# A change to a kernel

A Trainium2 kernel in Tile for eight cores. Each change is traced through the code before it is run; then its result is given, and at the end why.

## The inputs

From the reference program:

~~~python
D_MODEL = 1024
BATCH = 1
SEQ = 1024
DEPTH = 2
GRID_W = 64
CTX_LEN = 256
EPS = 1e-6
DN_HEADS = 4
DN_DK = 128
DN_DV = 128
DN_CHUNK = 64
DN_CONV_W = 3
QK_W = DN_HEADS * DN_DK
V_W = DN_HEADS * DN_DV
QKV_W = 2 * QK_W + V_W
POOL_WINDOWS = (2, 4, 8, 16)
POOL_GROUP = D_MODEL // 8
POOL_WIDTH = len(POOL_WINDOWS) * POOL_GROUP
MIX_WIDTH = V_W + POOL_WIDTH
EVEN_IN = QKV_W + V_W + 4 * DN_HEADS + POOL_WIDTH
SC_CONV_W = 3
N_EXPERTS = 16
D_EXPERT = D_MODEL // 2
EC_CAPACITY_FACTOR = 2
N_EVEN = (DEPTH + 1) // 2
N_ODD = DEPTH // 2
kernel_name = "hybrid_dit_deltanet_pool_shortconv_ecmoe"
_drawn_inputs = setup_float32
def setup_float32(seed: int = 0) -> dict:
    key = jax.random.key(0)
    ks = jax.random.split(key, 24)
    f32 = jnp.float32
    D = D_MODEL
    nrm = lambda k, shape, s: jax.random.normal(k, shape, f32) * s
    dt = jnp.exp(jax.random.uniform(ks[10], (N_EVEN, 2, DN_HEADS), f32, math.log(1e-3), math.log(1e-1)))
    return {
        "x": nrm(ks[0], (BATCH, SEQ, D), 1.0),
        "c": nrm(ks[1], (BATCH, D), 1.0),
        "ctx": nrm(ks[2], (BATCH, CTX_LEN, D), 1.0),
        "c_ctx": nrm(ks[3], (D,), 1.0),
        "ada_w": nrm(ks[4], (DEPTH, D, 6 * D), 0.5 * D ** -0.5),
        "ada_b": nrm(ks[5], (DEPTH, 6 * D), 0.02),
        "norm_mix": 1.0 + nrm(ks[6], (DEPTH, D), 0.02),
        "norm_ffn": 1.0 + nrm(ks[7], (DEPTH, D), 0.02),
        "norm_final": 1.0 + nrm(ks[8], (D,), 0.02),
        "ev_w_in": nrm(ks[9], (N_EVEN, D, EVEN_IN), D ** -0.5),
        "dn_conv": nrm(ks[11], (N_EVEN, DN_CONV_W, QKV_W), DN_CONV_W ** -0.5),
        "dn_a_log": jnp.log(jax.random.uniform(ks[12], (N_EVEN, 2, DN_HEADS), f32, 1.0, 16.0)),
        "dn_dt_bias": dt + jnp.log(-jnp.expm1(-dt)),
        "dn_norm": 1.0 + nrm(ks[13], (N_EVEN, DN_DV), 0.02),
        "pool_w": nrm(ks[14], (N_EVEN, len(POOL_WINDOWS), POOL_GROUP, POOL_GROUP), POOL_GROUP ** -0.5),
        "pool_scale": 1.0 + nrm(ks[15], (N_EVEN, POOL_WIDTH), 0.1),
        "ev_w_out": nrm(ks[16], (N_EVEN, MIX_WIDTH, D), MIX_WIDTH ** -0.5),
        "sc_w_in": nrm(ks[17], (N_ODD, D, 3 * D), D ** -0.5),
        "sc_conv": nrm(ks[18], (N_ODD, SC_CONV_W, D), SC_CONV_W ** -0.5),
        "sc_w_out": nrm(ks[19], (N_ODD, D, D), D ** -0.5),
        "router": nrm(ks[20], (DEPTH, D, N_EXPERTS), D ** -0.5),
        "w_gate": nrm(ks[21], (DEPTH, N_EXPERTS, D, D_EXPERT), D ** -0.5),
        "w_up": nrm(ks[22], (DEPTH, N_EXPERTS, D, D_EXPERT), D ** -0.5),
        "w_down": nrm(ks[23], (DEPTH, N_EXPERTS, D_EXPERT, D), D_EXPERT ** -0.5),
    }
def setup_float32(seed=0):
    import zlib
    import numpy as np
    out = dict(_drawn_inputs(seed))
    spreads = {}
    factors = {'ctx': 6.469,
     'c_ctx': 8.0,
     'norm_mix': 3.894,
     'norm_ffn': 6.113,
     'norm_final': 3.005,
     'dn_norm': 8.0}
    for name, (base, spread) in spreads.items():
        noise = np.random.default_rng([zlib.crc32(name.encode()), seed]).standard_normal(out[name].shape)
        drawn = base * np.exp(spread * noise) if base else spread * noise
        out[name] = __import__('jax').numpy.asarray(drawn.astype(out[name].dtype))
    for name, factor in factors.items():
        out[name] = (out[name] * factor).astype(out[name].dtype)
    return out
def setup_inputs():
    return {k: jnp.asarray(v).astype(jnp.bfloat16) for k, v in setup_float32(0).items()}
~~~

## The kernel

This version passes the check below. Parts that the changes do not touch are left out, as marked.

~~~python
from contextlib import ExitStack
import numpy as np
import concourse.bass as bass
from concourse import mybir
from concourse.libnrt import PhysicalAddress, get_dma_mask_from_physical, logical_to_physical_core_id
F32 = mybir.dt.float32
BF = mybir.dt.bfloat16
F16 = mybir.dt.float16
AF = mybir.ActivationFunctionType
ALU = mybir.AluOpType
AX = mybir.AxisListType
RG = [list(range(8))]
EPS = 1e-6
C8 = ("core_a", "core_b", "hbm")
def input_shard_spec():
    return {
        "ada_w": (None, C8, None),
        "c": (None, C8),
        "c_ctx": (C8,),
        "dn_a_log": (None, "hbm", ("core_a", "core_b")),
        "dn_dt_bias": (None, "hbm", ("core_a", "core_b")),
        "w_gate": (None, C8, None, None),
        "w_up": (None, C8, None, None),
        "w_down": (None, C8, None, None),
    }
def dbg(tc, name, ap):
    pass
# ... lines 28 to 53 left out
def kernel(tc, ins, outs):
    import ml_dtypes
    nc = tc.nc
    V, S, G, T, Y = nc.vector, nc.scalar, nc.gpsimd, nc.tensor, nc.sync
# ... lines 58 to 68 left out
    dr_s = S.partition_id() % 2
    def gather(dst, src, pat, kind="repeat"):
        with tc.collective(replica_groups=RG, shared_outs=[dst], sems=1) as cc:
            inc = cc.remote_dma_broadcast_einops(dst, src, remote_sem=cc.sems[0], **{kind: pat})
            cc.wait_inc(cc.sems[0], inc, acquire=[dst])
    def after(a, b):
        tc.add_manual_dep(a.ins, b.ins.name, mybir.DependencyInfo(mybir.DependencyClass.NoSync, mybir.DependencyReason.DATA), reason="order")
# ... lines 76 to 78 left out
    def ps(dt=F32, n=512):
        return psp.tile([128, n], dt, name="ps", tag="ps")
# ... lines 81 to 87 left out
    cc2 = pp.tile([128, 2], BF, name="cc2")
    Y.dma_start(out=cc2[:, 0:1], in_=ins["c"][0:1, :].rearrange("o p -> p o"))
    Y.dma_start(out=cc2[:, 1:2], in_=ins["c_ctx"][:].rearrange("(p o) -> p o", o=1))
    adaw = pj.tile([128, 6144], BF, name="adaw", tag="adaw")
    Y.dma_start(out=adaw[:, 0:2048], in_=ins["ada_w"][0, :, 0:2048])
    cst = pp.tile([128, 12 * 128], BF, name="cst")
    G.dma_start(out=cst[:], in_=c_b16[:, :])
    rowsA = pp.tile([128, 128], BF, name="rowsA")
# ... lines 96 to 98 left out
    wq = pj.tile([128, 8, 386], BF, name="wq")
    wi = ins["ev_w_in"][0].rearrange("(k p) c -> p k c", p=128)
    wg16 = pj.tile([128, 8, 16], BF, name="wg16")
    Y.dma_start(out=wg16[:], in_=wi[:, :, 2048:2064])
    perm = pp.tile([128, 128], BF, name="perm")
    Y.dma_start(out=perm[:], in_=c_perm[bass.ds(dr, 1), :, :].rearrange("o p c -> (o p) c"))
    xts = []
    def loadx(c):
        if c < 2:
            b = c + dr * (1 - 2 * c)
            src = ins["ctx"][0, bass.ds(b * 128, 128), :]
        else:
            b = (c - 2) + dr * (7 - 2 * (c - 2))
            src = ins["x"][0, bass.ds(b * 128, 128), :]
        xtc = pj.tile([128, 1024], BF, name="xt", tag="xt", bufs=6)
        xts.append(xtc)
        Y.dma_start(out=xtc[:], in_=src)
    for c in range(5):
        loadx(c)
    rowsB = pp.tile([38, 128], BF, name="rowsB")
# ... lines 119 to 127 left out
    ab = pp.tile([128, 2], BF, name="ab")
# ... lines 129 to 134 left out
    identf = pp.tile([128, 128], F32, name="identf")
    G.tensor_copy(identf[:], identb)
    ident16 = pp.tile([128, 128], F16, name="ident16")
    G.tensor_copy(ident16[:], identb)
    rev16 = pp.tile([128, 128], F16, name="rev16")
    G.tensor_copy(rev16[:], cst[:, 384:512])
    triuf = pp.tile([128, 128], F32, name="triuf")
    G.tensor_copy(triuf[:], cst[:, 128:256])
    permf = pp.tile([128, 128], F32, name="permf")
    G.tensor_copy(permf[:], perm[:])
    onesb = pp.tile([128, 128], BF, name="onesb")
    V.memset(onesb[:], 1.0)
    ones16 = pp.tile([128, 128], F16, name="ones16")
    V.memset(ones16[:], 1.0)
    onesf = pp.tile([128, 128], F32, name="onesf")
    V.memset(onesf[:], 1.0)
    nhalf = pp.tile([128, 16], F32, name="nhalf")
    V.memset(nhalf[:], -0.5)
    epsc = pp.tile([128, 1], F32, name="epsc")
    V.memset(epsc[:], EPS)
    phalf = pp.tile([128, 16], F32, name="phalf")
    V.memset(phalf[:], 0.5)
    iorf = pp.tile([128, 128], F32, name="iorf")
    G.iota(iorf[:], [[1, 128]], base=0, channel_multiplier=0, allow_small_or_imprecise_dtypes=True)
    tinyu = pp.tile([128, 128], F32, name="tinyu")
    G.tensor_scalar(tinyu[:], striub, 1e-37, 1.0, op0=ALU.mult, op1=ALU.mult)
    iorow = pp.tile([128, 128], F16, name="iorow")
    G.tensor_copy(iorow[:], iorf[:])
    def rsq(dst, src, scale):
        n = src.shape[1]
        t = pp.tile([128, 16], F32, name="rsqt", tag="rsqt", bufs=4)
        V.tensor_scalar(t[:, 0:n], src, scale, EPS, op0=ALU.mult, op1=ALU.add)
        G.tensor_tensor(out=dst, in0=t[:, 0:n], in1=nhalf[:, 0:n], op=ALU.pow)
    adA = pp.tile([128, 16, 2], F32, name="adA")
    adAr = pp.tile([128, 8, 32], F32, name="adAr")
    colA = pp.tile([128, 128], F32, name="colA")
    colB = pp.tile([128, 38], F32, name="colB")
    colB16 = pp.tile([128, 33], F16, name="colB16")
    colBb = pp.tile([128, 33], BF, name="colBb")
    mdA = pp.tile([128, 16, 2], F32, name="mdA")
    mixT = mp.tile([128, 8, 128], F16, name="mixT")
    sz = mp.tile([128, 512], F32, name="sz")
    QH = mp.tile([128, 1280], F16, name="QH")
    KH = mp.tile([128, 1280], F16, name="KH")
    VH = mp.tile([128, 1280], F16, name="VH")
    rstdx = mp.tile([128, 10], F32, name="rstdx")
    gatec = mp.tile([128, 10, 2], F32, name="gatec")
    DU = mp.tile([128, 10, 128], F32, name="DU")
    qdE = mp.tile([128, 10, 128], F16, name="qdE")
    h16 = mp.tile([128, 8, 128], F16, name="h16")
    wx = pj.tile([128, 8, 386], F16, name="wx")
    wc = pj.tile([128, 8, 386], F16, name="wc", tag="wc")
    bh = pj.tile([128, 8, 4], BF, name="bh")
    xT = pj.tile([128, 8, 1280], BF, name="xT")
    ssx = pj.tile([128, 10], F32, name="ssx")
    rb = pj.tile([128, 1280], F32, name="rb", tag="rb")
    rsh = pj.tile([128, 2, 10], BF, name="rsh")
    up = cv.tile([128, 3, 1284], F16, name="up")
    dg = cv.tile([128, 9, 128], F16, name="dg")
    bcv = cv.tile([128, 3, 2], F32, name="bcv")
    scd = pp.tile([128, 24, 128], BF, name="scd")
    sm = lambda nm: mp.tile([128, 10], F32, name=nm)
    v3 = lambda p, n: p[:, 0:128 * n].rearrange("p (c t) -> p c t", t=128)
    groups = [(0, 256, wc, 1), (256, 512, wx, 259), (768, 512, wx, 771)]
    csh = pp.tile([128, 4], BF, name="csh")
    def ada_part(w, j0, j1, dst, nv):
        p = ps()
        for j in range(j0, j1):
            T.matmul(p[:, 4 * (j - j0):4 * (j - j0) + 4], lhsT=w[:, 128 * j:128 * j + 128], rhs=csh[:], start=True, stop=True)
        n = j1 - j0
        m1 = pp.tile([128, 48, 4], F32, name="adam", tag="adam", bufs=2)
        V.tensor_copy(m1[:, 0:n, :], p[:, 0:4 * n].rearrange("p (a b) -> p a b", b=4))
        V.tensor_add(dst, m1[:, 0:n, 0:nv], m1[:, 0:n, 2:2 + nv])
    def AB(sc, sh, nrm, nm):
        a = pp.tile([128, 8], F32, name=nm + "a")
        V.scalar_tensor_tensor(a[:], sc, 1.0, nrm, op0=ALU.add, op1=ALU.mult)
        return a, sh
    def xsq(c):
        jk = pj.tile([128, 1024], BF, name="jk", tag="jk", bufs=1)
        S.activation(jk[:], xts[c][:], AF.Square, accum_out=ssx[:, c:c + 1])
    def xtr(c):
        p = ps(BF, 1024)
        for k in range(8):
            T.transpose(p[:, 128 * k:128 * k + 128], xts[c][:, 128 * k:128 * k + 128], perm[:])
        V.tensor_copy(xT[:, :, 128 * c:128 * c + 128], p[:].rearrange("p (k t) -> p k t", k=8))
    def rstds(c0, n):
        sl = slice(c0, c0 + n)
        rsq(rstdx[:, sl], ssx[:, sl], 1.0 / 1024)
        V.tensor_copy(rsh[:, 0, sl], rstdx[:, sl])
        V.tensor_sub(rsh[:, 1, sl], rstdx[:, sl], rsh[:, 0, sl])
    def rbrow(c0, n):
        p = ps()
        for c in range(n):
            for v in range(2):
                T.matmul(p[:, 128 * c:128 * c + 128], lhsT=rsh[:, v, c0 + c:c0 + c + 1].broadcast_to([128, 128]), rhs=perm[:], start=(v == 0), stop=(v == 1))
        S.copy(rb[:, 128 * c0:128 * (c0 + n)], p[:, 0:128 * n])
    pend = []
    def evac():
        for a in pend:
            V.tensor_mul(*a)
        pend.clear()
    def project(g, bs, now=True):
        (t0, n, w, u0) = groups[g]
        for b in bs:
            p = ps()
            for k in range(8):
                T.matmul(p[:, 0:n], lhsT=w[:, k, 128 * b:128 * b + 128], rhs=xT[:, k, t0:t0 + n], start=(k == 0), stop=(k == 7))
            pend.append((up[:, b, u0:u0 + n], p[:, 0:n], rb[:, t0:t0 + n]))
            if now:
                evac()
    rowp = {}
    def decayA(c0, n):
        p = rowp[c0] = ps()
        for i in range(n):
            T.matmul(p[:, 128 * i:128 * i + 128], lhsT=ld[:, c0 + i:c0 + i + 1].broadcast_to([128, 128]), rhs=triuf[:], start=(i == 0), stop=(i == n - 1), skip_group_check=True)
        if c0:
            S.activation(qdE[:, c0:c0 + n, :], v3(p, n), AF.Exp)
    def decayB(c0, n):
        p = rowp[c0]
        T.matmul(v3(p, n), lhsT=identb, rhs=nmask.unsqueeze(1).broadcast_to([128, n, 128]), start=False, stop=True, skip_group_check=True)
        for i in range(n):
            c = c0 + i
            S.activation(DU[:, c, :], p[:, 128 * i:128 * i + 128], AF.Exp, bias=ngam[:, c:c + 1])
    ET = mybir.EngineType
    es_man = ExitStack()
    es_man.enter_context(tc.manual_schedule(engines={ET.PE, ET.Activation, ET.DVE}))
    ccf = pp.tile([128, 2], F32, name="ccf")
    V.tensor_scalar(ccf[:], cc2[:], -80.0, None, op0=ALU.max)
    cs = pp.tile([128, 2], F32, name="cs")
# ... lines 264 to 269 left out
    ada_part(adaw, 0, 16, adA[:], 2)
    gather(adAr[:], adA[:].rearrange("p a b -> p (a b)"), "R p f -> S p R f")
    for b in (1, 0, 2):
        V.tensor_copy(wq[0:1, 0, 128 * b:128 * b + 1], adA[0:1, 0, 0:1])
# ... lines 274 to 276 left out
    xown = mp.tile([128, 1024], BF, name="xown")
    Y.dma_start(out=xown[:], in_=ins["x"][0, bass.ds(pid * 128, 128), :])
    plm = mp.tile([128, 4, 128], F16, name="plm")
    Y.dma_start(out=plm[:], in_=c_pool[:, :].rearrange("p (g c) -> p g c", g=4))
    pwb = mp.tile([128, 4, 128], BF, name="pwb")
    Y.dma_start(out=pwb[:], in_=ins["pool_w"][0].rearrange("g c d -> c g d"))
    adaw1 = pj.tile([128, 6144], BF, name="adaw1")
    Y.dma_start(out=adaw[:, 2048:6144], in_=ins["ada_w"][0, :, 2048:6144])
    Y.dma_start(out=adaw1[:], in_=ins["ada_w"][1])
    wzp = mp.tile([128, 8, 1024], BF, name="wzp", tag="wzp")
# ... lines 287 to 328 left out
    sso = mp.tile([128, 1], F32, name="sso")
    jk = pj.tile([128, 1024], BF, name="jk", tag="jk", bufs=1)
# ... lines 331 to 337 left out
    rso = mp.tile([128, 1], F32, name="rso")
# ... lines 339 to 356 left out
    gb4 = pj.tile([128, 4, 2], F32, name="gb4")
    V.tensor_copy(gb4[:], pg[:, 0:8].rearrange("p (a b) -> p a b", b=2))
    gbi = pj.tile([128, 2, 2], F32, name="gbi")
    V.tensor_add(gbi[:], gb4[:, 0:2, :], gb4[:, 2:4, :])
    abf = mp.tile([128, 2], F32, name="abf")
    V.tensor_copy(abf[:], ab[:])
    V.tensor_add(gbi[:, :, 1:2], gbi[:, :, 1:2], abf[:, 1:2].unsqueeze(1).broadcast_to([128, 2, 1]))
    rsp = pj.tile([128, 10], F32, name="rsp")
# ... lines 365 to 372 left out
    ea = mp.tile([128, 1], F32, name="ea")
# ... lines 374 to 399 left out
    xn = mp.tile([128, 1024], F16, name="xn")
# ... lines 401 to 406 left out
    adB = pp.tile([128, 80], F32, name="adB")
    ada_part(adaw, 16, 48, adB[:, 0:32].unsqueeze(2), 1)
    ada_part(adaw1, 0, 48, adB[:, 32:80].unsqueeze(2), 1)
    adBr = pj.tile([128, 1280], F32, name="adBr", tag="wc")
    adBv = adBr[:, 0:640].rearrange("p (r f) -> p r f", r=8)
    gather(adBv, adB[:], "R p f -> S p R f")
    mdB = pp.tile([128, 80], F32, name="mdB")
    bs4 = pj.tile([128, 3, 4], F32, name="bs4")
    V.tensor_copy(bs4[:], pb[:, 0:12].rearrange("p (a b) -> p a b", b=4))
    bsum = pj.tile([128, 3, 2], F32, name="bsum")
    V.tensor_add(bsum[:], bs4[:, :, 0:2], bs4[:, :, 2:4])
    bneg = pj.tile([128, 3, 2], F32, name="bneg")
# ... lines 419 to 421 left out
    wsum = pj.tile([128, 3], F32, name="wsum")
# ... lines 423 to 436 left out
    pss = psp.tile([128, 512], F32, name="pss", tag="ps")
    rqs, skb, rki = sm("rqs"), sm("skb"), sm("rki")
    def conv(b):
        H = (QH, KH, VH)[b]
        sqs = []
        for (t0, n, w, u0) in groups:
# ... lines 443 to 447 left out
            if b < 2:
                sq = cv.tile([128, 512], BF, name="sq", tag="sq", bufs=3)
# ... lines 450 to 473 left out
    def load_expert(layer, nm, gate=None):
        src, sh = {"wut": ("w_up", [128, 2, 8, 512]), "wgt": ("w_gate", [128, 2, 8, 512]), "wdt": ("w_down", [128, 2, 4, 1024])}[nm]
        t = pe.tile(sh, BF, name=nm, tag=nm)
        for e in range(2):
            if gate is not None:
                V.tensor_copy(t[0:1, e, 0, 0:1], gate)
            Y.dma_start(out=t[:, e], in_=ins[src][layer, e].rearrange("(k p) f -> p k f", p=128))
        wts.setdefault(layer, {})[nm] = t
    rtf, rtb = [], []
    for layer in range(2):
        rt = pp.tile([128, 8, 16], BF, name="rt", tag="rt", bufs=2)
        Y.dma_start(out=rt[:], in_=ins["router"][layer].rearrange("(k p) e -> p k e", p=128))
        r = pp.tile([128, 8, 16], F32, name="rtf", tag="rtf", bufs=2)
# ... lines 487 to 490 left out
    big = lambda nm, dt=F16, n=128, tag=None: dp.tile([128, 10, n], dt, name=nm, tag=tag or nm)
    QS = ((0, 4), (4, 3), (7, 3))
# ... lines 493 to 495 left out
    def hilo(col):
        hl = pp.tile([128, 2, 8], BF, name="hl", tag="hl", bufs=8)
        V.tensor_copy(hl[:, 0, :], col)
        V.tensor_sub(hl[:, 1, :], col, hl[:, 0, :])
        return hl
    def rowform(col, nm, hl=None):
        r = prp[0].tile([128, 1024], F32, name="row" + nm, tag="row" + nm, bufs=1)
        if hl is None:
            hl = hilo(col)
        for q in range(2):
            p = ps()
            for k in range(4):
                for v in range(2):
                    T.matmul(p[:, 128 * k:128 * k + 128], lhsT=hl[:, v, 4 * q + k:4 * q + k + 1].broadcast_to([128, 128]), rhs=identb, start=(v == 0), stop=(v == 1))
            S.copy(r[:, 512 * q:512 * q + 512], p[:])
        return r
    def brow(B2, layer):
        pbr = ps()
        for k in range(8):
            T.matmul(pbr[:, 0:16], lhsT=B2[:, k:k + 1].broadcast_to([128, 128]), rhs=rtf[layer][:, k, :], start=(k == 0), stop=(k == 7))
        BR = pp.tile([128, 16], F32, name=f"BR{layer}")
        V.tensor_copy(BR[:], pbr[:, 0:16])
        return BR
    def moe_rows0():
        sh, sc, g2 = mdB[:, 8:16], mdB[:, 16:24], mdB[:, 24:32]
        A2, B2 = AB(sc, sh, colA[:, 112:120], "m20")
        return rowform(A2[:], "A2"), rowform(B2, "B2"), rowform(g2, "g2"), brow(B2, 0)
    l1r = {}
    def prep1():
        A2, B2 = AB(mdB[:, 64:72], mdB[:, 56:64], colA[:, 120:128], "m21")
        for nm, col in (("g1", mdB[:, 48:56]), ("A2", A2[:]), ("B2", B2), ("g2", mdB[:, 72:80])):
            l1r[nm + "hl"] = hilo(col)
        l1r["BR"] = brow(B2, 1)
    def row1(nm):
        l1r[nm] = rowform(None, nm, l1r[nm + "hl"])
    U = big("U")
    QK = big("QK")
    X = big("X")
    Yt = big("Yt")
    KV = big("KV", F16, 256)
# ... lines 536 to 538 left out
    def prep(q):
# ... lines 540 to 548 left out
        t1 = dp.tile([128, 4, 128], F16, name="t1", tag="t1", bufs=2)
# ... lines 550 to 553 left out
    def k_half(c0, n=5):
        p = ps(F16, 1024)
        for i in range(n):
            T.transpose(p[:, 128 * i:128 * i + 128], KH[:, 128 * (c0 + i):128 * (c0 + i) + 128], ident16[:])
        sl = slice(c0, c0 + n)
        V.tensor_tensor(out=KV[:, sl, 0:128], in0=v3(p, n), in1=sb(egc, c0, n), op=ALU.mult)
        V.tensor_tensor(out=Kd[:, sl, :], in0=v3(p, n), in1=sb(kdc, c0, n), op=ALU.mult)
    def v_half(c0, n=5):
        p = ps(F16, 1024)
        for i in range(n):
            T.transpose(p[:, 128 * i:128 * i + 128], VH[:, 128 * (c0 + i):128 * (c0 + i) + 128], ident16[:])
        for i in range(n):
            S.mul(KV[:, c0 + i, 128:256], p[:, 128 * i:128 * i + 128], rki[:, c0 + i:c0 + i + 1])
# ... lines 567 to 572 left out
    es_cv.close()
    prp.append(es.enter_context(tc.sbuf_pool(name="pr", bufs=1, side="right", reuse_waits="tile")))
    x1 = prp[0].tile([128, 1024], F32, name="x1")
    prep(1)
# ... lines 577 to 597 left out
    plr = pj.tile([128, 512], F16, name="plr")
    S.copy(plr[:], pl[:])
    wob = mp.tile([128, 8, 1024], BF, name="wob", tag="wzp")
    Y.dma_start(out=wob[:], in_=ins["ev_w_out"][0].rearrange("(k p) c -> p k c", p=128))
    for lv in range(1, 7):
        Um = Ums[lv]
        for qi, (c0, n) in enumerate(QS):
            p = ps()
            for i in range(n):
                T.matmul(p[:, 128 * i:128 * i + 128], lhsT=Um[:, c0 + i, :], rhs=X[:, c0 + i, :], start=True, stop=True)
            S.mul(Pn[:, c0:c0 + n, :], v3(p, n), -1.0)
        for qi, (c0, n) in enumerate(QS):
            sl = slice(c0, c0 + n)
            if lv < 6:
                p3 = ps()
                onact = qi < 2
                for i in range(n):
                    T.matmul(p3[:, 128 * i:128 * i + 128], lhsT=Yt[:, c0 + i, :], rhs=Pn[:, c0 + i, :], start=True, stop=not onact)
                    if onact:
                        T.matmul(p3[:, 128 * i:128 * i + 128], lhsT=ident16[:], rhs=X[:, c0 + i, :], start=False, stop=True)
                if onact:
                    S.copy(X[:, sl, :], v3(p3, n))
                else:
                    V.tensor_tensor(out=X[:, sl, :], in0=X[:, sl, :], in1=v3(p3, n), op=ALU.add)
            p2 = ps()
            for i in range(n):
                T.matmul(p2[:, 128 * i:128 * i + 128], lhsT=Pn[:, c0 + i, :], rhs=Yt[:, c0 + i, :], start=True, stop=True)
            V.tensor_tensor(out=Yt[:, sl, :], in0=Yt[:, sl, :], in1=v3(p2, n), op=ALU.add)
        if lv == 3:
            for (c0, n) in ((2, 4), (6, 4)):
                p = ps()
                for i in range(n):
                    c = c0 + i
                    T.matmul(p[:, 128 * i:128 * i + 128], lhsT=KH[:, 128 * c:128 * c + 128], rhs=QH[:, 128 * c:128 * c + 128], start=True, stop=True)
                V.tensor_tensor(out=QK[:, c0:c0 + n, :], in0=v3(p, n), in1=DU[:, c0:c0 + n, :], op=ALU.mult)
        if lv == 1:
            k_half(0)
        if lv == 2:
            k_half(5)
        if lv == 3:
            pgm = ps()
            for g in range(4):
                T.matmul(pgm[:, 128 * g:128 * g + 128], lhsT=plr[:, 128 * g:128 * g + 128], rhs=plm[:, g, :], start=True, stop=True)
            gmr = pj.tile([128, 512], F16, name="gmr")
            V.tensor_copy(gmr[:], pgm[:])
        if lv == 4:
            ppl = ps()
            for g in range(4):
                T.matmul(ppl[:, 128 * g:128 * g + 128], lhsT=pwb[:, g, :], rhs=gmr[:, 128 * g:128 * g + 128], start=True, stop=True)
            for g in range(4):
                S.mul(mixT[:, 4 + g, :], ppl[:, 128 * g:128 * g + 128], colB[:, 33 + g:34 + g])
    es_man.close()
    WU = big("WU", F16, 256)
    MT = big("MT")
    RT = big("RT")
    for g in range(5):
        c0 = 2 * g
        p = ps()
        for i in range(2):
            T.matmul(p[:, 256 * i:256 * i + 256], lhsT=Yt[:, c0 + i, :], rhs=KV[:, c0 + i, :], start=True, stop=True)
        for i in range(2):
            S.mul(WU[:, c0 + i, :], p[:, 256 * i:256 * i + 256], skb[:, c0 + i:c0 + i + 1])
        p2 = ps()
        for i in range(2):
            c = c0 + i
            T.matmul(p2[:, 128 * i:128 * i + 128], lhsT=WU[:, c, 0:128], rhs=Kd[:, c, :], start=True, stop=True)
            if g > 0:
                T.matmul(p2[:, 256 + 128 * i:256 + 128 * i + 128], lhsT=WU[:, c, 0:128], rhs=QK[:, c, :], start=True, stop=True)
        V.tensor_tensor(out=MT[:, c0:c0 + 2, :], in0=cdI[:, c0:c0 + 2, :], in1=v3(p2, 2), op=ALU.subtract)
        if g > 0:
            V.tensor_tensor(out=RT[:, c0:c0 + 2, :], in0=qd[:, c0:c0 + 2, :], in1=p2[:, 256:512].rearrange("p (c t) -> p c t", t=128), op=ALU.subtract)
    osend = dp.tile([128, 8, 128], F16, name="osend")
    St = big("St")
    for c in range(10):
        if c < 9:
            p = ps()
            T.matmul(p[:, 0:128], lhsT=Kd[:, c, :], rhs=WU[:, c, 128:256], start=True, stop=(c == 0))
            if c > 0:
                T.matmul(p[:, 0:128], lhsT=MT[:, c, :], rhs=St[:, c, :], start=False, stop=True)
            lastst = V.tensor_copy(St[:, c + 1, :], p[:, 0:128])
        if c >= 2:
            p = ps()
            T.matmul(p[:, 0:128], lhsT=QK[:, c, :], rhs=WU[:, c, 128:256], start=True, stop=False)
            T.matmul(p[:, 0:128], lhsT=RT[:, c, :], rhs=St[:, c, :], start=False, stop=True)
            cc_ = c - 2
            S.mul(osend[:, bass.ds(cc_ + dr_s * (7 - 2 * cc_), 1), :].rearrange("p a b -> p (a b)"), p[:, 0:128], rqs[:, c:c + 1])
    orecv = dp.tile([128, 8, 128], F16, name="orecv")
    gather(orecv[:], osend[:], "R p S f -> S p R f", kind="rearrange")
    scdop = V.tensor_tensor(out=scd[:], in0=identb.unsqueeze(1).broadcast_to([128, 24, 128]), in1=colBb[:, 9:33].unsqueeze(2).broadcast_to([128, 24, 128]), op=ALU.mult)
    after(scdop, lastst)
    g1r = rowform(mdB[:, 0:8], "g1")
    rows0 = moe_rows0()
    prep1()
    def head(hd, xres, A2r, q):
        if not hd:
            hd += [prp[0].tile([128, 1024], F32, name="tt", tag="tt", bufs=1), pp.tile([128, 2], F32, name="ssm", tag="ssm", bufs=2), []]
        tt, ss, tps = hd
        sl = slice(512 * q, 512 * q + 512)
        V.tensor_mul(tt[:, sl], xres[:, sl], A2r[:, sl])
        pj_ = ps()
        S.activation(pj_[:], xres[:, sl], AF.Square, accum_out=ss[:, q:q + 1])
    hd0, hd1 = [], []
    orv = orecv[:].rearrange("p (h d) f -> p h d f", d=2)
    p = ps()
    pv = p[:].rearrange("p (h f) -> p h f", h=4)
    T.matmul(pv, lhsT=ident16[:], rhs=orv[:, :, 0, :], start=True, stop=False)
    T.matmul(pv, lhsT=rev16[:], rhs=orv[:, :, 1, :], start=False, stop=True)
    osq = dp.tile([128, 512], F32, name="osq")
    S.activation(osq[:], p[:], AF.Square)
    ss4 = dp.tile([128, 4], F32, name="ss4")
    V.tensor_reduce(ss4[:], osq[:].rearrange("p (h f) -> p h f", h=4), axis=AX.X, op=ALU.add)
    rs4 = dp.tile([128, 4], F32, name="rs4")
    rsq(rs4[:], ss4[:], 1.0 / 128)
    on = dp.tile([128, 512], F16, name="on")
    for h in range(4):
        V.scalar_tensor_tensor(on[:, 128 * h:128 * h + 128], p[:, 128 * h:128 * h + 128], rs4[:, h:h + 1], sz[:, 128 * h:128 * h + 128], op0=ALU.mult, op1=ALU.mult)
    p = ps(F16, 1024)
    for h in range(4):
        T.transpose(p[:, 128 * h:128 * h + 128], on[:, 128 * h:128 * h + 128], ident16[:])
    V.tensor_scalar(mixT[:, 0:4, :], p[:, 0:512].rearrange("p (h f) -> p h f", h=4), colB[:, 37:38], None, op0=ALU.mult)
    for q in range(2):
        p = ps()
        for k in (4, 5, 6, 7, 0, 1, 2, 3):
            T.matmul(p[:], lhsT=mixT[:, k, :], rhs=wob[:, k, 512 * q:512 * q + 512], start=(k == 4), stop=(k == 3))
        sl = slice(512 * q, 512 * q + 512)
        V.tensor_mul(x1[:, sl], p[:], g1r[:, sl])
        V.tensor_add(x1[:, sl], x1[:, sl], xown[:, sl])
        head(hd0, x1, rows0[0], q)
    es_dl.close()
    es_pb.close()
    es_mix.close()
    dbg(tc, "x1", x1[:])
    lp = es.enter_context(tc.sbuf_pool(name="l1", bufs=1, reuse_waits="tile"))
    swi = lp.tile([128, 8, 3072], BF, name="swi")
    def moe(layer, rows, xres, hd, hook1, hookB):
        A2r, B2r, g2r, BR = rows
        wgt, wut, wdt = (wts[layer][nm] for nm in ("wgt", "wut", "wdt"))
        with tc.sbuf_pool(name=f"moe{layer}", bufs=1, reuse_waits="tile") as qp:
            es_m = ExitStack()
            es_m.enter_context(tc.manual_schedule(engines={ET.PE, ET.Activation, ET.DVE}))
            tt, ss, tps = hd
            rs = qp.tile([128, 1], F32, name="rs")
            hi = qp.tile([128, 8, 128], BF, name="hi", tag="xg", bufs=2)
            lo = qp.tile([128, 8, 128], BF, name="lo", tag="xg", bufs=2)
            pl = ps()
            for q in range(2):
                p = ps()
                for k in range(4):
                    T.transpose(p[:, 128 * k:128 * k + 128], tt[:, 512 * q + 128 * k:512 * q + 128 * k + 128], identf[:])
                tps.append(p)
            for q in range(2):
                pq = tps[q][:].rearrange("p (k t) -> p k t", k=4)
                S.copy(hi[:, 4 * q:4 * q + 4, :], pq)
                if q == 1:
                    V.tensor_add(rs[:], ss[:, 0:1], ss[:, 1:2])
                    rsq(rs[:], rs[:], 1.0 / 1024)
                V.tensor_tensor(out=lo[:, 4 * q:4 * q + 4, :], in0=pq, in1=hi[:, 4 * q:4 * q + 4, :], op=ALU.subtract)
                for v, h in enumerate((hi, lo)):
                    for k in range(4 * q, 4 * q + 4):
                        T.matmul(pl[:, 0:16], lhsT=h[:, k, :], rhs=rtb[layer][:, k, :], start=(q == 0 and v == 0 and k == 0), stop=(q == 1 and v == 1 and k == 7))
            lg = qp.tile([128, 16], F32, name="lg")
            V.scalar_tensor_tensor(lg[:], pl[:, 0:16], rs[:], BR[:], op0=ALU.mult, op1=ALU.add)
            mx = qp.tile([128, 1], F32, name="mx")
            V.tensor_reduce(mx[:], lg[:], axis=AX.X, op=ALU.max, negate=True)
            aff = qp.tile([128, 16], F32, name="aff")
            sme = qp.tile([128, 1], F32, name="sme")
            S.activation(aff[:], lg[:], AF.Exp, bias=mx[:], scale=1.0, accum_out=sme[:])
            V.reciprocal(sme[:], sme[:])
            V.tensor_scalar(aff[:], aff[:], sme[:], None, op0=ALU.mult)
            ac = qp.tile([128, 8, 2], F32, name="ac")
            gather(ac[:], aff[:].rearrange("p (s e) -> p s e", e=2), "R p S f -> S p R f", kind="rearrange")
            h2b = qp.tile([128, 1024], F16, name="h2b", tag="xg", bufs=2)
            V.scalar_tensor_tensor(h2b[:], tt[:], rs[:], B2r[:], op0=ALU.mult, op1=ALU.add)
            h2a = qp.tile([128, 8, 1024], F16, name="h2a", tag="h2a")
            gather(h2a[:], h2b[:], "R p f -> S p R f")
            hookB(0)
            Sg = qp.tile([128, 8, 2, 128], BF, name="Sg")
            ars, dgs = [], []
            for e in range(2):
                ar = qp.tile([128, 1024], F32, name="ar", tag="ar", bufs=2)
                for q in range(2):
                    p = ps()
                    for b in range(4):
                        T.matmul(p[:, 128 * b:128 * b + 128], lhsT=ac[:, 4 * q + b, e:e + 1].broadcast_to([128, 128]), rhs=identf[:], start=True, stop=True)
                    S.copy(ar[:, 512 * q:512 * q + 512], p[:])
                ars.append(ar)
            def diag(e):
                d = prp[0].tile([128, 8, 128], F32, name="d", tag="tt", bufs=1)
                arv = ars[e][:].rearrange("p (b t) -> p b t", b=8)
                G.tensor_tensor(out=d[:], in0=arv, in1=ac[:, :, e:e + 1].broadcast_to([128, 8, 128]), op=ALU.subtract)
                G.tensor_tensor(out=d[:], in0=d[:], in1=tinyu[:].unsqueeze(1).broadcast_to([128, 8, 128]), op=ALU.subtract)
                dgs.append(d)
            def compare(e, C, b):
                ar, sc, m = ars[e], ac[:, b, e:e + 1], 128 * (b + 1)
                if b < 7:
                    V.tensor_scalar(C[:, b, m:1024], ar[:, m:1024], sc, None, op0=ALU.is_le)
                if b > NR:
                    V.tensor_scalar(C[:, b, 128 * NR:128 * b], ar[:, 128 * NR:128 * b], sc, None, op0=ALU.is_lt)
            def later(e, C, b, kr):
                jk = qp.tile([128, 1024], BF, name="jk", tag="ys", bufs=2)
                m = 128 * (b + 1)
                S.activation(jk[:, m:1024], C[:, b, m:1024], AF.Copy, scale=-1.0, bias=1.0, accum_out=kr[:, b:b + 1])
            def count(pr, C, b):
                for i in range(b + 1 if b < NR else NR, 8):
                    if i != b:
                        T.matmul(pr[:, i:i + 1], lhsT=C[:, b, 128 * i:128 * i + 128], rhs=onesb[:, 0:1], start=(b == 0 and i == 1), stop=False, skip_group_check=True)
            def select(e, pr, kr):
                D = qp.tile([128, 8, 128], BF, name="D", tag=("Eq", "sg")[e], bufs=1)
                V.tensor_scalar(D[:], dgs[e][:], 0.0, None, op0=ALU.is_lt)
                if e == 0:
                    diag(1)
                for i in range(8):
                    T.matmul(pr[:, i:i + 1], lhsT=D[:, i, :], rhs=onesb[:, 0:1], start=False, stop=(i == 7), skip_group_check=True)
                rk = qp.tile([128, 8], F16, name="rk", tag="rk", bufs=2)
                V.tensor_add(rk[:], pr[:, 0:8], kr[:])
                for h in range(2):
                    V.tensor_tensor(out=Sg[:, 4 * h:4 * h + 4, e, :], in0=iorow[:].unsqueeze(1).broadcast_to([128, 4, 128]), in1=rk[:, 4 * h:4 * h + 4].unsqueeze(2).broadcast_to([128, 4, 128]), op=ALU.is_equal)
            def fetch(e):
                xg = qp.tile([128, 8, 128], F16, name="xg", tag="xg", bufs=2)
                for q in range(2):
                    p = ps()
                    for k in range(4 * q, 4 * q + 4):
                        for b in range(8):
                            T.matmul(p[:, 128 * (k - 4 * q):128 * (k - 4 * q) + 128], lhsT=h2a[:, b, 128 * k:128 * k + 128], rhs=Sg[:, b, e, :], start=(b == 0), stop=(b == 7))
                    (V.tensor_copy if q and e else S.copy)(xg[:, 4 * q:4 * q + 4, :], p[:].rearrange("p (k t) -> p k t", k=4))
                return xg
            def hidden(e, xg):
                pG, pU = ps(), ps()
                for f in range(4):
                    for k in range(8):
                        T.matmul(pG[:, 128 * f:128 * f + 128], lhsT=wgt[:, e, k, 128 * f:128 * f + 128], rhs=xg[:, k, :], start=(k == 0), stop=(k == 7))
                sg = qp.tile([128, 512], F32, name="sg", tag="sg", bufs=1)
                S.activation(sg[:], pG[:], AF.Silu)
                for f in range(4):
                    for k in range(8):
                        T.matmul(pU[:, 128 * f:128 * f + 128], lhsT=wut[:, e, k, 128 * f:128 * f + 128], rhs=xg[:, k, :], start=(k == 0), stop=(k == 7))
                hid = qp.tile([128, 512], BF, name="hid", tag="hid", bufs=2)
                V.tensor_mul(hid[:], sg[:], pU[:])
                return hid
            def down(e, hid):
                ys = qp.tile([128, 2, 512], BF, name="ys", tag="ys", bufs=2)
                ya = qp.tile([128, 2, 8, 512], BF, name="ya", tag=("h2a", "big")[e])
                for q in range(2):
                    p = ps()
                    for f in range(4):
                        T.matmul(p[:], lhsT=hid[:, 128 * f:128 * f + 128], rhs=wdt[:, e, f, 512 * q:512 * q + 512], start=(f == 0), stop=(f == 3))
                    V.scalar_tensor_tensor(ys[:, q, :], p[:], gt[:, e:e + 1], g2r[:, 512 * q:512 * q + 512], op0=ALU.mult, op1=ALU.mult)
                    gather(ya[:, q], ys[:, q, :], "R p f -> S p R f")
                return ya
            NR = 3
            krs = []
            for e in range(2):
                kr = qp.tile([128, 8], F32, name="kr", tag="kr", bufs=2)
                G.memset(kr[:], 0.0)
                krs.append(kr)
            diag(0)
            C = qp.tile([128, 8, 1024], BF, name="C", tag="big")
            pr = ps()
            for b in range(8):
                compare(0, C, b)
                if b < NR:
                    later(0, C, b, krs[0])
                count(pr, C, b)
            hook1(h2a)
            select(0, pr, krs[0])
            ahl = qp.tile([128, 8, 2, 2], BF, name="ahl")
            V.tensor_copy(ahl[:, :, :, 0], ac[:])
            V.tensor_sub(ahl[:, :, :, 1], ac[:], ahl[:, :, :, 0])
            C = qp.tile([128, 8, 1024], BF, name="C", tag="big")
            for b in range(8):
                compare(1, C, b)
                if b < NR:
                    later(1, C, b, krs[1])
            xg0 = fetch(0)
            pr = ps()
            for b in range(8):
                count(pr, C, b)
            select(1, pr, krs[1])
            SgA = qp.tile([128, 16, 128], BF, name="SgA")
            STa = qp.tile([128, 8, 2, 128], BF, name="STa")
            gather(SgA[:].rearrange("p (r e) t -> p r (e t)", e=2), Sg[:].rearrange("p b e t -> p b (e t)"), "R p S f -> S p R f", kind="rearrange")
            hid0 = hidden(0, xg0)
            xg1 = fetch(1)
            pgt = ps()
            for e in range(2):
                for b in range(8):
                    T.matmul(pgt[:, 2 * e:2 * e + 2], lhsT=Sg[:, b, e, :], rhs=ahl[:, b, e, :], start=(b == 0), stop=(b == 7))
            g4 = qp.tile([128, 2, 2], F32, name="g4")
            V.tensor_copy(g4[:], pgt[:, 0:4].rearrange("p (a b) -> p a b", b=2))
            gt = qp.tile([128, 2], F32, name="gt")
            V.tensor_add(gt[:], g4[:, :, 0], g4[:, :, 1])
            yal = [down(0, hid0)]
            hid1 = hidden(1, xg1)
            yal.append(down(1, hid1))
            for h in range(2):
                p = ps(BF, 1024)
                for i in range(8):
                    T.transpose(p[:, 128 * i:128 * i + 128], SgA[:, 8 * h + i, :], identb)
                S.copy(STa[:, 4 * h:4 * h + 4, :, :].rearrange("p r e t -> p (r e t)"), p[:])
            es_m.close()
            pc = [ps(), ps()]
            for e in range(2):
                for q in range(2):
                    for r in range(8):
                        T.matmul(pc[q][:], lhsT=STa[:, r, e, :], rhs=yal[e][:, q, r, :], start=(e == 0 and r == 0), stop=(e == 1 and r == 7), skip_group_check=True)
            for q in range(2):
                V.tensor_add(xres[:, 512 * q:512 * q + 512], xres[:, 512 * q:512 * q + 512], pc[q][:])
    def load_swi(js, gate, cp):
        for j in js:
            cp(swi[0:1, 0, 1024 * j:1024 * j + 1], gate)
        for j in js:
            Y.dma_start(out=swi[:, :, 1024 * j:1024 * j + 1024], in_=ins["sc_w_in"][0].rearrange("(k p) c -> p k c", p=128)[:, :, 1024 * j:1024 * j + 1024])
    load_swi((1,), x1[0:1, 0:1], V.tensor_copy)
    def hookB_0(b):
        for nm in ("g1", "A2"):
            row1(nm)
    moe(0, rows0, x1, hd0, lambda h2a: load_swi((2, 0), h2a[0:1, 7, 0:1], S.copy), hookB_0)
    g1r = l1r["g1"]
    A1, B1 = AB(mdB[:, 40:48], mdB[:, 32:40], colA[:, 104:112], "m11")
    with tc.sbuf_pool(name="scm", bufs=1, reuse_waits="tile") as qp:
        swo = qp.tile([128, 8, 1024], BF, name="swo")
        V.tensor_copy(swo[0:1, 0, 0:1], x1[0:1, 1023:1024])
        Y.dma_start(out=swo[:], in_=ins["sc_w_out"][0].rearrange("(k p) c -> p k c", p=128))
        load_expert(1, "wut", x1[0:1, 0:1])
        ss = qp.tile([128, 1], F32, name="ss")
        rs = qp.tile([128, 1], F32, name="rs")
        jk = qp.tile([128, 1024], F32, name="jk")
        S.activation(jk[:], x1[:], AF.Square, accum_out=ss[:])
        rsq(rs[:], ss[:], 1.0 / 1024)
        xn = qp.tile([128, 1024], F16, name="xn")
        V.tensor_scalar(xn[:], x1[:], rs[:], None, op0=ALU.mult)
        row1("g2")
        row1("B2")
        p = ps(F16, 1024)
        for k in range(8):
            T.transpose(p[:, 128 * k:128 * k + 128], xn[:, 128 * k:128 * k + 128], ident16[:])
        hT = qp.tile([128, 8, 128], F16, name="hT")
        for k in range(8):
            if k % 2:
                V.tensor_scalar(hT[:, k, :], p[:, 128 * k:128 * k + 128], A1[:, k:k + 1], B1[:, k:k + 1], op0=ALU.mult, op1=ALU.add)
            else:
                S.activation(hT[:, k, :], p[:, 128 * k:128 * k + 128], AF.Identity, scale=A1[:, k:k + 1], bias=B1[:, k:k + 1])
        pad = qp.tile([128, 8, 130], BF, name="pad")
        gcs = qp.tile([128, 8, 128], F32, name="gcs")
        def proj(j, q):
            p = ps()
            for i in range(4):
                m = 1024 * j + 128 * (4 * q + i)
                for k in range(8):
                    T.matmul(p[:, 128 * i:128 * i + 128], lhsT=swi[:, k, m:m + 128], rhs=hT[:, k, :], start=(k == 0), stop=(k == 7))
            return p
        for q in range(2):
            pc = proj(1, q)
            S.copy(gcs[:, 4 * q:4 * q + 4, :], v3(pc, 4))
            px = proj(2, q)
            V.tensor_mul(pad[:, 4 * q:4 * q + 4, 1:129], gcs[:, 4 * q:4 * q + 4, :], v3(px, 4))
        edge = qp.tile([128, 2, 8], BF, name="edge")
        V.tensor_copy(edge[:, 0, :], pad[:, :, 1])
        V.tensor_copy(edge[:, 1, :], pad[:, :, 128])
        eall = qp.tile([128, 8, 16], BF, name="eall")
        gather(eall[:], edge[:].rearrange("p a b -> p (a b)"), "R p f -> S p R f")
        load_expert(1, "wgt", eall[0:1, 0, 0:1])
        load_expert(1, "wdt", eall[0:1, 0, 0:1])
        epad = qp.tile([128, 10, 16], BF, name="epad")
        V.memset(epad[:], 0.0)
        V.tensor_copy(epad[:, 1:9, :], eall[:])
        V.tensor_copy(pad[:, :, 0], epad[:, bass.ds(pid_v, 1), 8:16].rearrange("p a b -> p (a b)"))
        V.tensor_copy(pad[:, :, 129], epad[:, bass.ds(pid_v + 2, 1), 0:8].rearrange("p a b -> p (a b)"))
        uT = qp.tile([128, 8, 128], BF, name="uT")
        for q in range(2):
            pb = proj(0, q)
            gbs = qp.tile([128, 4, 128], F32, name="gbs", tag="gbs", bufs=2)
            S.copy(gbs[:], v3(pb, 4))
            pcv = ps()
            for i in range(4):
                k = 4 * q + i
                for t in range(3):
                    T.matmul(pcv[:, 128 * i:128 * i + 128], lhsT=scd[:, 8 * t + k, :], rhs=pad[:, k, t:t + 128], start=(t == 0), stop=(t == 2))
            V.tensor_mul(uT[:, 4 * q:4 * q + 4, :], gbs[:], v3(pcv, 4))
        for q in range(2):
            p = ps()
            for k in range(8):
                T.matmul(p[:], lhsT=uT[:, k, :], rhs=swo[:, k, 512 * q:512 * q + 512], start=(k == 0), stop=(k == 7))
            sl = slice(512 * q, 512 * q + 512)
            V.tensor_mul(jk[:, sl], p[:], g1r[:, sl])
            V.tensor_add(x1[:, sl], x1[:, sl], jk[:, sl])
            head(hd1, x1, l1r["A2"], q)
    dbg(tc, "x3", x1[:])
    rows1 = tuple(l1r[n] for n in ("A2", "B2", "g2", "BR"))
    nfr = prp[0].tile([128, 1024], BF, name="nfr", tag="rowg1", bufs=1)
    Y.dma_start(out=nfr[:], in_=ins["norm_final"][:].partition_broadcast(128))
    def warm(b):
        p = ps()
        for i in range(10):
            T.matmul(p[:], lhsT=identb, rhs=cst[:, 512:1024], start=True, stop=True)
    moe(1, rows1, x1, hd1, lambda h: None, warm)
    oa = pe.tile([128, 8, 1024], BF, name="oa", tag="wut")
    G.memset(oa[:], 0.0)
    with tc.sbuf_pool(name="fin", bufs=1) as qp:
        ss = qp.tile([128, 2], F32, name="ss")
        rs = qp.tile([128, 1], F32, name="rs")
        jk = qp.tile([128, 1024], BF, name="jk")
        xg_ = qp.tile([128, 1024], F32, name="xg_")
        for q in range(2):
            sl = slice(512 * q, 512 * q + 512)
            S.activation(jk[:, sl], x1[:, sl], AF.Square, accum_out=ss[:, q:q + 1])
        V.tensor_add(rs[:], ss[:, 0:1], ss[:, 1:2])
        rsq(rs[:], rs[:], 1.0 / 1024)
        for q in range(2):
            sl = slice(512 * q, 512 * q + 512)
            V.tensor_mul(xg_[:, sl], x1[:, sl], nfr[:, sl])
        ob = qp.tile([128, 2, 512], BF, name="ob")
        V.tensor_scalar(ob[:, 0], xg_[:, 0:512], rs[:], None, op0=ALU.mult)
        S.mul(ob[:, 1], xg_[:, 512:1024], rs[:])
        oaq = oa[:].rearrange("p (q r) c -> p q (r c)", q=2).rearrange("p q (r c) -> p q r c", c=512)
        with tc.collective(replica_groups=RG, shared_outs=[oa[:]], sems=2) as cc:
            for arm in tc.SwitchCoreId([ET.Pool], n=512):
                rank = arm.logical % 8
                chip = arm.logical - rank
                def route(src):
                    ps_, pd = (logical_to_physical_core_id(chip + k, arm.node_id_4, trn_type="TRN2") for k in (src, 0))
                    return get_dma_mask_from_physical(ps_, pd), PhysicalAddress.from_phys(pd)
                total = 1 + sum(bin(route(k)[0]).count("1") for k in range(1, 8))
                mask, pa = route(rank)
                for q in range(2):
                    if rank:
                        cc.remote_dma(oaq[:, q, rank], ob[:, q], remote_sem=cc.sems[q], pid=int(pa.pnc), routing_id=arm.pa.rid, dma_engine_mask=mask)
                    else:
                        cc.remote_sem_update(cc.sems[q], pid=int(pa.pnc), routing_id=arm.pa.rid, dma_engine_mask=mask & -mask)
                if not rank:
                    for q in range(2):
                        cc.wait_inc(cc.sems[q], total, acquire=[oaq[:, q]])
        ov = out[0].rearrange("(r p) (q c) -> q p r c", p=128, q=2)
        for q in range(2):
            Y.dma_start(out=ov[q, :, 0], in_=ob[:, q])
        for q in range(2):
            Y.dma_start(out=ov[q, :, 1:8], in_=oaq[:, q, 1:8])
    es.close()
~~~

## The check

Each version is built for the chip and then run in the instruction-level simulator with its race detector on. The run must end, and the outputs must be finite and agree with the reference within bounds. A version can fail by a data race, a semaphore race, a deadlock, NaN or inf, wrong values, a read of memory that it has not written, or a refusal by the build. The simulator fills memory that was never written with NaN and refuses most reads of bytes that still belong to an earlier tile. Tile gives a tile its slot at its first write; tiles of one tag take their slots in the order in which the code first writes them, while other ready work may be reordered; a deadlock over slots is found when the kernel is built.

## Change 1, to the kernel above

~~~diff
--- before.py
+++ after.py
@@ -802,7 +802,7 @@
                     if i != b:
                         T.matmul(pr[:, i:i + 1], lhsT=C[:, b, 128 * i:128 * i + 128], rhs=onesb[:, 0:1], start=(b == 0 and i == 1), stop=False, skip_group_check=True)
             def select(e, pr, kr):
-                D = qp.tile([128, 8, 128], BF, name="D", tag=("Eq", "sg")[e], bufs=1)
+                D = qp.tile([128, 8, 128], BF, name="D", tag="Eq", bufs=1)
                 V.tensor_scalar(D[:], dgs[e][:], 0.0, None, op0=ALU.is_lt)
                 if e == 0:
                     diag(1)
@@ -821,13 +821,15 @@
                             T.matmul(p[:, 128 * (k - 4 * q):128 * (k - 4 * q) + 128], lhsT=h2a[:, b, 128 * k:128 * k + 128], rhs=Sg[:, b, e, :], start=(b == 0), stop=(b == 7))
                     (V.tensor_copy if q and e else S.copy)(xg[:, 4 * q:4 * q + 4, :], p[:].rearrange("p (k t) -> p k t", k=4))
                 return xg
-            def hidden(e, xg):
+            def hidden(e, xg, mid=None):
                 pG, pU = ps(), ps()
                 for f in range(4):
                     for k in range(8):
                         T.matmul(pG[:, 128 * f:128 * f + 128], lhsT=wgt[:, e, k, 128 * f:128 * f + 128], rhs=xg[:, k, :], start=(k == 0), stop=(k == 7))
                 sg = qp.tile([128, 512], F32, name="sg", tag="sg", bufs=1)
                 S.activation(sg[:], pG[:], AF.Silu)
+                if mid:
+                    mid()
                 for f in range(4):
                     for k in range(8):
                         T.matmul(pU[:, 128 * f:128 * f + 128], lhsT=wut[:, e, k, 128 * f:128 * f + 128], rhs=xg[:, k, :], start=(k == 0), stop=(k == 7))
@@ -872,11 +874,12 @@
             pr = ps()
             for b in range(8):
                 count(pr, C, b)
-            select(1, pr, krs[1])
             SgA = qp.tile([128, 16, 128], BF, name="SgA")
             STa = qp.tile([128, 8, 2, 128], BF, name="STa")
-            gather(SgA[:].rearrange("p (r e) t -> p r (e t)", e=2), Sg[:].rearrange("p b e t -> p b (e t)"), "R p S f -> S p R f", kind="rearrange")
-            hid0 = hidden(0, xg0)
+            def second():
+                select(1, pr, krs[1])
+                gather(SgA[:].rearrange("p (r e) t -> p r (e t)", e=2), Sg[:].rearrange("p b e t -> p b (e t)"), "R p S f -> S p R f", kind="rearrange")
+            hid0 = hidden(0, xg0, second)
             xg1 = fetch(1)
             pgt = ps()
             for e in range(2):
@@ -988,7 +991,7 @@
     Y.dma_start(out=nfr[:], in_=ins["norm_final"][:].partition_broadcast(128))
     def warm(b):
         p = ps()
-        for i in range(10):
+        for i in range(6):
             T.matmul(p[:], lhsT=identb, rhs=cst[:, 512:1024], start=True, stop=True)
     moe(1, rows1, x1, hd1, lambda h: None, warm)
     oa = pe.tile([128, 8, 1024], BF, name="oa", tag="wut")
~~~

### Trace

1. The hunks, in order.
   - `select`: the tag of `D` goes from `("Eq", "sg")[e]` to `"Eq"`, `bufs=1`. `D` is `[128, 8, 128]` BF, 2048 bytes per partition. Tags touched: `Eq`, `sg`.
   - `hidden`: gains `mid=None` and calls it after the Silu of `pG`, before the `pU` matmuls. PSUM tiles `pG`, `pU`, and `pr` through the callback.
   - The body of `moe`: `select(1, pr, krs[1])` and the gather into `SgA` move into `second()`, passed to `hidden(0, xg0, second)`.
   - `warm`: 10 matmuls become 6, into one `ps` tile.

2. Tag sizes. `sg` in `hidden` is `[128, 512]` F32, 2048 bytes. `D` in BF is 8*128*2 = 2048 bytes. The `Eq` slot held a 2048-byte `D` and still does; the `sg` slot still holds 2048 bytes. The pool total does not move.

3. Order on `Eq`. First writes are D0 in `select(0)` and D1 in `select(1)`. Can D1 wait on something behind itself? D0 is read by eight matmuls, `lhsT=D[:, i, :]`, in `select(0)`. On PE they precede `fetch(0)`, the second `count` loop, the `pG` matmuls and D1's matmuls. D1's writer is a DVE `tensor_scalar`, so DVE waits for PE work already behind it. The slot comes free.

4. Order on `sg`. Writers are now sg0 (Silu in `hidden(0)`) and sg1 (Silu in `hidden(1)`). With the old tag and the new order, D1 would come after sg0 in one slot. sg0 is freed by `V.tensor_mul(hid[:], sg[:], pU[:])`, which needs `pU`, whose matmuls follow D1's matmuls on PE: a cycle. The new `tag="Eq"` takes D1 out of that slot, so the cycle is absent. sg1 waits for the hid0 multiply, which needs sg0 and `pU` of expert 0; on PE that `pU` precedes `fetch(1)` and the second `pG`. Closed.

5. Engine orders under `manual_schedule` for PE, Activation and DVE, from the second `C` onward.
   - PE: `fetch(0)`, `count` b=0..7, `pG` (32 matmuls), D1 matmuls i=0..7, `pU` (32), `fetch(1)`, `pgt`, `down(0)`.
   - DVE: `compare(1, ...)`, D1, rk, Sg in two halves (e=1), hid0 multiply, the q=1 copy of xg1, `g4`.
   - ACT: `later(1, ...)` for b=0,1,2, two copies of xg0, Silu 0, the q=0 copy of xg1, Silu 1.
   
   Cross edges: D1 needs `dgs[1]`; the D1 matmuls need D1; rk needs those matmuls and `krs[1]`; hid0 needs Silu 0 and `pU`. `pG` needs xg0, from ACT copies that need only `fetch(0)`. Every edge goes from earlier code to later code and no queue reverses one.

6. Is `dgs[1]` there when D1 reads it? `if e == 0: diag(1)` runs inside `select(0)`, so the list has two entries. The second `d` uses tag `tt`, `bufs=1`, and waits for D0's DVE read of the first `d`, which is issued just before. GpSimd writes `d` in two instructions on the same tile, and Tile orders those through its access history. D1's read comes later than before and lengthens that `d`'s life; the next `tt` is the `head(hd1, ...)` tile in layer 0, written after `moe` returns. Nothing in between wants the slot.

7. PSUM slots. The buffer count of `psp` is set in lines left out. Does the longer life of `pr` need a certain count? First writes run fetch p, fetch p, `pr`, `pG`, `pU`, fetch p. `pr` is freed by `V.tensor_add(rk[:], pr[:, 0:8], kr[:])`, after the D1 matmuls. `pU` is first written only after those matmuls on PE, though `pG, pU = ps(), ps()` stands above; a slot goes out at first write. With just two slots, `pr` and `pG` fill them, and `pU` waits for Silu 0 or the rk add, neither depending on `pU`. No count of two or more deadlocks here.

8. The accumulation in `pr`. Its one start is `start=(b == 0 and i == 1)`. With `NR = 3`: b=0 covers i=1..7 and opens with i=1; b=1 covers 2..7; b=2 covers 3..7; b=3..7 covers 3..7 without i=b. Column 0 is first written by D1's i=0 with `start=False`. The PSUM page of the Trainium skill says a starting matmul clears the written-bits over its whole 2 KiB bank on the quadrants it writes, so column 0 overwrites cleanly. What is new is 32 `pG` matmuls between the counts and D1, four of them groups with `start=(k == 0)`. They clear bits only in `pG`'s bank; two live PSUM tiles never share a bank, and `pr` is live until the rk add. The sums survive.

9. Names in `second`. `pr` is read at call time; its last assignment before the call is the `pr = ps()` just above the count loop, and no later one exists. `SgA`, `Sg` and `krs` are bound earlier. `hidden(1, xg1)` has `mid=None` and skips the call. `gt` in `down` is bound before `down(0, hid0)`, as before.

10. Who reads `Sg[:, b, 1, :]`, and when? `fetch(0)` reads e=0 only. `fetch(1)` and `pgt` read e=1 and stand after `hidden(0, xg0, second)`, so the write in `select(1)` is traced first and Tile adds the wait. The gather source covers both halves and follows `select(1)` inside `second`.

11. The gather. It still follows the `h2a` gather and precedes the first `ya` gather, the same sequence on all eight cores. `SgA` is first read by the transposes after `down(1, hid1)`. Should the completion wait sit on a compute queue right after the gather, it depends on peers' Sg, produced by `select(1)` work that precedes the `pU` matmuls on every core. No core needs another's `pU` to reach that point. `ya` of expert 1 shares tag `big` with the second `C`, whose last readers are the counts; those kept their place.

12. Other slots of tag `xg` (`bufs=2`): hi, lo, h2b, xg0, xg1. xg0 is read by `pG` and `pU`; xg1 takes the slot of h2b, whose send preceded. Reader order is unchanged.

13. `warm`. All matmuls use `start=True, stop=True` into `p`, which nothing reads. Six write the same bytes as ten; `cst[:, 512:1024]` is unchanged. This touches only PE activity, hence speed.

14. Weighing. No operand changes engine, memory or dtype, and the arithmetic is the same in another order. The riskiest new access is D1's write after sg0, closed by `tag="Eq"`; the next is `pr` held open across `pG`, closed by separate banks. Unseen lines carry only the PSUM buffer count, which step 7 does not need beyond two. The forecast is a pass.

Verdict before the run: it passes the check (chance of passing: 95 in 100).

### Result

The version passed the check.

## Why change 1 passed

A near version deadlocked:

~~~text
concourse.bass_interp.DeadlockException: Deadlock detected!
Tile nfr_2889 (needed by I-2890, InstDMACopy from kernel.py::991) is waiting for a slot of tag 'rowg1' of pool 'pr' (bufs=1); all of that tag's slots are held by rowg1_1881.
Tile D_2202 (needed by I-2203, InstTensorScalarPtr from kernel.py::806) is waiting for a slot of tag 'sg' of pool 'moe0' (bufs=1); all of that tag's slots are held by sg_2200.
If the tiles on a line above must be live at the same time, raise bufs= for their tag or give some of them another tag.
Core 0, ins I-2204, InstMatmult from kernel.py::810 deadlocked waiting for instruction I-2203, InstTensorScalarPtr from kernel.py::806 to complete in instruction I-2204
[cut]
~~~

From that version to this one:

~~~diff
--- before.py
+++ after.py
@@ -803,5 +803,5 @@
                         T.matmul(pr[:, i:i + 1], lhsT=C[:, b, 128 * i:128 * i + 128], rhs=onesb[:, 0:1], start=(b == 0 and i == 1), stop=False, skip_group_check=True)
             def select(e, pr, kr):
-                D = qp.tile([128, 8, 128], BF, name="D", tag=("Eq", "sg")[e], bufs=1)
+                D = qp.tile([128, 8, 128], BF, name="D", tag="Eq", bufs=1)
                 V.tensor_scalar(D[:], dgs[e][:], 0.0, None, op0=ALU.is_lt)
                 if e == 0:
~~~

The easiest place to break is D1, the `D` tile of expert 1. `second()` now runs inside `hidden(0, xg0, second)`, after `S.activation(sg[:], pG[:], AF.Silu)` and before the `pU` matmuls.

The near version kept `tag=("Eq", "sg")[e]`, so D1 wanted the single `sg` slot that Silu 0 had just filled. That slot frees only after `V.tensor_mul(hid[:], sg[:], pU[:])`. `pU` stands on PE behind the `select` matmuls, which read D1.

The message shows this cycle: D_2202 waits for a slot of `sg` held by sg_2200, and matmul I-2204 waits for I-2203, D1's writer. The nfr_2889 line is likely a consequence: later work never reached.

With `tag="Eq"`, D1 waits for its slot only on D0's eight matmuls, which precede `fetch(0)` on PE. The deciding rule comes from the code and the message: with `bufs=1`, a tile's first write must not wait for a release that lies behind that tile's own readers on a queue held in order.

In the kernel before the change the same `sg` tag was safe because `select(1, pr, krs[1])` stood before `hidden(0, xg0)`, so D1 held the slot first and sg0 followed. The near version's deadlock was found at build and gives no program.

On a chip. No chip run of this version is shown, and a pass in the simulator leaves that open.

The trace in hindsight. Step 4 decided it: it derived the `sg` cycle that the near version's message then showed, and named `tag="Eq"` as the line that removes it. The recount agrees: D and sg are 2048 bytes each, `pG` and `pU` take 32 matmuls each, and D1 takes eight.

Step 7 could not see the PSUM buffer count, which stands in left-out lines, and argued that any count of two or more is enough; the pass shows that the real count suffices, not that two would. Step 11 left open where the gather's wait sits. `cc.wait_inc` by default executes nothing and holds no engine; later accesses to `SgA` on this core wait, and those come after `down(1, hid1)`. The run also settles the longer life of `pr` in step 8 for the simulator.

To carry over. When a block is moved between the write and the last read of a `bufs=1` tile, check whether any tile in that block shares its tag, and whether the release lies behind the block's own readers on an engine scheduled by hand.
